# Two-layer transformer trunk with mixed attention, gating and squared-ReLU MLP

A Trainium2 kernel in Tile, and a series of changes to it. Each change is traced through the code, then its result is given.

Weight pieces stream from HBM through four `raw` tiles; `split_one` turns each into a rounded `hi` and a remainder `lo`, and every projection sums three matmul products of such halves in PSUM. Per layer, `MIX_ORDER` walks value, query-key and gate pieces, while attention work is queued as `units` and run a few at a time between them. The softmax heads subtract a row maximum, the `att_c` heads build their weights from cumulative log terms, and the results meet in `oT`, are gated into `mg` and are added to `xres`. The MLP accumulates its down projection in the four banks of `acc2`; the last layer does so in token-major form and ends with the final norm. All cross-engine order comes from tracked tile dependencies and from slot reuse within each tag.

## The inputs

The reference program's inputs, by name, type and shape:

~~~text
x: float32 [1, 256, 1024]
norm_mix: float32 [2, 1024]
w_in: float32 [2, 1024, 7680]
w_out_a: float32 [2, 256, 1024]
w_out_b: float32 [2, 384, 1024]
w_out_c: float32 [2, 384, 1024]
w_o: float32 [2, 1024, 1024]
norm_mlp: float32 [2, 1024]
w_up: float32 [2, 1024, 4096]
w_down: float32 [2, 4096, 1024]
norm_final: float32 [1024]
~~~

## The kernel

This version passes the check below.

~~~python
import math
from contextlib import ExitStack
import numpy as np
import concourse.bass as bass
import concourse.tile as tile
from concourse import mybir
from concourse._compat import with_exitstack
F32 = mybir.dt.float32
F32R = mybir.dt.float32r
AF = mybir.ActivationFunctionType
ALU = mybir.AluOpType
P = 128
D = 1024
KT = D // P
S = 256
DEPTH = 2
DH = 64
N_A, N_B, N_C = 12, 6, 6
N_HEADS = N_A + N_B + N_C
MIX = N_HEADS * DH
D_FF = 4 * D
EPS = 1e-6
NEG = -1e30
SCALE = DH ** -0.5
PIECES = 140
RAW_BUFS = 4
W_BUFS = 6
AHEAD = 3
T_BUFS = 2
WPRI = 300
RPRI = 1000
NPRI = 0
QK_BUFS = 6
WK = 5
WARM = 11
START = "w0 x0 w0 x1 w1 x2 w1 x3 w2 x4 x5 w3 x6 x7".split()
NORM_ACT = False
TAIL = 4
SKEW = 2
UNIT_RATE = {"v": 2, "qk": 1, "g": 2}
SWAP = [8, 9, 10, 11, 12, 13, 14, 15, 0, 1, 2, 3, 4, 5, 6, 7] + list(range(16, 32))
QK_A = [[0, 2, 4], [1, 3, 5]]
QK_B = [6, 7, 8]
QK_C = [9, 10, 11]
MIX_ORDER = [("v", 0), ("v", 1), ("v", 2), ("qk", 9), ("qk", 0), ("qk", 2), ("qk", 4), ("g", 0), ("qk", 10), ("qk", 1),
             ("qk", 3), ("qk", 5), ("g", 1), ("qk", 11), ("qk", 6), ("qk", 7), ("g", 2), ("qk", 8), ("g", 3), ("g", 4),
             ("g", 5), ("g", 6), ("g", 7)]
MIX_LEN = {"v": 4, "qk": 2, "g": 3}
ATT_AFTER = {("qk", 4): ("a", 0), ("qk", 5): ("a", 1), ("qk", 9): ("c", 0), ("qk", 10): ("c", 1), ("qk", 11): ("c", 2),
             ("qk", 6): ("b", 0), ("qk", 7): ("b", 1), ("qk", 8): ("b", 2)}
@with_exitstack
def trunk(ctx: ExitStack, tc: tile.TileContext, w, x, norms, gfin, consts, out):
    nc = tc.nc
    pe, dve, act, pool = nc.tensor, nc.vector, nc.scalar, nc.gpsimd
    cp = ctx.enter_context(tc.tile_pool(name="cp", bufs=1))
    sp = ctx.enter_context(tc.tile_pool(name="sp", bufs=1))
    ps = ctx.enter_context(tc.tile_pool(name="ps", bufs=1, space=bass.MemoryType.PSUM))
    act.preload_act_table_set("natural_log_exp_and_others")
    uid = [0]
    def T(tag, shape, bufs, dt=F32):
        uid[0] += 1
        return sp.tile(shape, dt, tag=tag, name=f"{tag}_{uid[0]}", bufs=bufs)
    def PS(tag, shape, bufs):
        uid[0] += 1
        return ps.tile(shape, F32, tag=tag, name=f"{tag}_{uid[0]}", bufs=bufs)
    def mm_bank():
        return PS("mm", [P, 512], 2)
    def s_bank():
        return PS("s", [P, 2, 512], 2)
    def t_bank():
        return PS("t", [P, 512], 2)
    raw = {}
    parts = {}
    def load(n, cuts=1):
        t = T("raw", [P, 1024], RAW_BUFS)
        c = 1024 // cuts
        raw[n] = t
        for i in range(cuts):
            nc.sync.dma_start(t[:, i * c:(i + 1) * c], w[n][:, i * c:(i + 1) * c])
            yield
    def split(n):
        for i in range(n, min(n + 1 + AHEAD, DEPTH * PIECES)):
            if i not in parts:
                with tc.high_priority(offset=WPRI):
                    split_one(i)
        return parts[n]
    def split_one(n):
        if n not in raw:
            for _ in load(n):
                pass
        r = raw[n]
        hi = T("wh", [P, 1024], W_BUFS, F32R)
        lo = T("wl", [P, 1024], W_BUFS, F32R)
        step = 512 if n < 2 else 1024
        for c in range(0, 1024, step):
            act.activation(hi[:, c:c + step], r[:, c:c + step], AF.Copy)
            dve.tensor_tensor(lo[:, c:c + step], r[:, c:c + step], hi[:, c:c + step].bitcast(F32), op=ALU.subtract)
        parts[n] = (hi, lo)
    xres = cp.tile([P, KT, S], F32, name="xres")
    cst = {}
    def const(k, src, q):
        cst[k] = cp.tile(list(src.shape), F32, name=f"c_{k}")
        q.dma_start(cst[k], src)
    ones = cp.tile([P, P], F32, name="ones")
    pool.memset(ones, 1.0)
    warm = t_bank()
    for _ in range(WARM):
        pe.matmul(warm[:, 0:P], ones, ones, start=True, stop=True)
    const("norms", norms, nc.scalar)
    head = [load(0, 2), load(1, 2), load(2), load(3)]
    for o in START:
        if o[0] == "x":
            nc.sync.dma_start(xres[:, int(o[1])], x[:, int(o[1])])
        else:
            next(head[int(o[1])])
    for k in ("ident", "rope", "maskA", "maskB"):
        const(k, consts[k], nc.sync)
    tri_raw = T("wk", [P, 2, P], WK)
    nc.sync.dma_start(tri_raw, consts["tri"])
    ident = cst["ident"]
    mhalf = cp.tile([P, 2], F32, name="mhalf")
    pool.memset(mhalf, -0.5)
    tri = cp.tile([P, 2, P], F32R, name="tri")
    act.activation(tri, tri_raw, AF.Copy)
    negtri, negones = tri[:, 0], tri[:, 1]
    def hilo_slot():
        return T("hl", [P, 2, KT, S], 2, F32R)
    def norm_split(hl, nrm, d):
        g = cst["norms"][:, nrm, d:d + 1]
        act.activation(hl[:, 0, d], xres[:, d], AF.Copy, scale=g)
        dve.scalar_tensor_tensor(hl[:, 1, d], xres[:, d], g, hl[:, 0, d].bitcast(F32),
                                 op0=ALU.mult, op1=ALU.subtract)
    def sumsq(d, acc):
        if d == 0:
            act.activation(acc, xres[:, d], AF.Square)
        else:
            sq = T("sq", [P, S], 3)
            act.activation(sq, xres[:, d], AF.Square)
            pool.tensor_tensor(acc, acc, sq, op=ALU.add)
    def rms_cols(acc):
        p = t_bank()
        for h in range(2):
            pe.matmul(p[:, h:h + 1], acc[:, h * P:(h + 1) * P], ones[:, 0:1], start=True, stop=True)
        r = T("rc", [P, 2], 8)
        dve.tensor_scalar(r, p[:, 0:2], 1.0 / D, EPS, op0=ALU.mult, op1=ALU.add)
        rc = T("rc", [P, 2], 8)
        pool.tensor_tensor(rc, r, mhalf, op=ALU.pow)
        return rc
    def bcast(rc):
        dg = T("sq", [P, 2, P], 3)
        for h in range(2):
            dve.tensor_scalar(dg[:, h], ident, rc[:, h:h + 1], None, op0=ALU.mult)
        p = t_bank()
        pe.matmul(p[:, 0:S], ones, dg.rearrange("p a b -> p (a b)"), start=True, stop=True)
        return p[:, 0:S]
    def proj(dst, n, hl, nk=KT, first=True, last=True, koff=0, woff=0):
        hi, lo = split(n)
        for k in range(nk):
            c = (woff + k) * P
            a = (first and k == 0)
            z = (last and k == nk - 1)
            pe.matmul(dst, lo[:, c:c + P], hl[:, 0, koff + k], start=a, stop=False, skip_group_check=True)
            pe.matmul(dst, hi[:, c:c + P], hl[:, 0, koff + k], start=False, stop=False, skip_group_check=True)
            pe.matmul(dst, hi[:, c:c + P], hl[:, 1, koff + k], start=False, stop=z, skip_group_check=True)
    acc = T("acc", [P, S], 1)
    hl = hilo_slot()
    for d in range(KT):
        norm_split(hl, 0, d)
        if d == 0:
            pool.tensor_tensor(acc, xres[:, d], xres[:, d], op=ALU.mult)
        else:
            sq = T("sq", [P, S], 3)
            pool.tensor_tensor(sq, xres[:, d], xres[:, d], op=ALU.mult)
            pool.tensor_tensor(acc, acc, sq, op=ALU.add)
    for layer in range(DEPTH):
        base = layer * PIECES
        xs = hl
        with tc.high_priority(offset=RPRI):
            rcol = rms_cols(acc)
            Rp = bcast(rcol)
            R = T("R", [P, S], 1)
            act.activation(R, Rp, AF.Copy)
        xh = hilo_slot()
        def normalized():
            for d in range(KT):
                t = T("sq", [P, S], 3)
                g = cst["norms"][:, 2 * layer, d:d + 1]
                dve.scalar_tensor_tensor(t, xres[:, d], g, R, op0=ALU.mult, op1=ALU.mult)
                act.activation(xh[:, 0, d], t, AF.Copy)
                dve.tensor_tensor(xh[:, 1, d], t, xh[:, 0, d].bitcast(F32), op=ALU.subtract)
        V = {}
        def v_chunk(c, n):
            if c == 0:
                pv = [mm_bank(), mm_bank()]
            else:
                sb = s_bank()
                pv = [sb[:, 0], sb[:, 1]]
            for q in range(4):
                hi, lo = split(n + q)
                for kk in range(2):
                    k = 2 * q + kk
                    wsl = slice(kk * 512, kk * 512 + 512)
                    for t in range(2):
                        tsl = slice(t * P, t * P + P)
                        pe.matmul(pv[t], xs[:, 0, k, tsl], lo[:, wsl], start=k == 0, stop=False)
                        pe.matmul(pv[t], xs[:, 0, k, tsl], hi[:, wsl], start=False, stop=False)
                        pe.matmul(pv[t], xs[:, 1, k, tsl], hi[:, wsl], start=False, stop=k == KT - 1)
            V[c] = T("V", [P, 2, 8, 2, DH], 3, F32R)
            for t in range(2):
                p3 = pv[t].rearrange("p (a b) -> p a b", b=DH)
                vh, vl = V[c][:, t, :, 0], V[c][:, t, :, 1]
                act.activation(vh, p3, AF.Copy, scale=rcol[:, t:t + 1])
                dve.scalar_tensor_tensor(vl, p3, rcol[:, t:t + 1], vh.bitcast(F32), op0=ALU.mult, op1=ALU.subtract)
            if c == 0:
                with tc.high_priority(offset=NPRI):
                    normalized()
        QK = {}
        def qk_pair(f, n):
            p = mm_bank()
            proj(p[:, 0:S], n, xh)
            proj(p[:, S:2 * S], n + 1, xh)
            p3 = p.rearrange("p (a b) -> p a b", a=2)
            t = T("qk", [P, 2, S], QK_BUFS)
            if f < 9:
                sh = T("sh", [P, 2, S], T_BUFS)
                dve.stream_shuffle(sh.rearrange("p a b -> p (a b)"), p, SWAP)
                dve.tensor_tensor(t, p3, cst["rope"][:, 0:1].to_broadcast([P, 2, S]), op=ALU.mult)
                dve.tensor_tensor(sh, sh, cst["rope"][:, 1:2].to_broadcast([P, 2, S]), op=ALU.mult)
                dve.tensor_tensor(t, t, sh, op=ALU.add)
            else:
                act.activation(t[:, 0], p3[:, 0], AF.Copy, scale=SCALE)
                act.activation(t[:, 1], p3[:, 1], AF.Copy)
            QK[f] = t
        def scores(dst, f, j, qs, ks):
            t, own = QK[f], slice(j * DH, j * DH + DH)
            pe.matmul(dst, t[own, 0, qs], t[own, 1, ks], start=True, stop=True, skip_group_check=True)
        def scores_t(dst, f, j, qs, ks, first):
            t, own = QK[f], slice(j * DH, j * DH + DH)
            pe.matmul(dst, t[own, 1, ks], t[own, 0, qs], start=first, stop=True, skip_group_check=True)
        oT = hilo_slot()
        last_exp = [None]
        T0, T1, TT = slice(0, P), slice(P, S), slice(0, S)
        def o_head(po, oF, j):
            tmp = T("tmp", [DH, S], 2)
            act.activation(tmp, po[DH:P, 0:S], AF.Copy)
            dve.tensor_tensor(oF[j * DH:(j + 1) * DH], po[0:DH, 0:S], tmp, op=ALU.add)
        def o_split(oF, kt):
            last_exp[0] = act.activation(oT[:, 0, kt], oF, AF.Copy)
            dve.tensor_tensor(oT[:, 1, kt], oF, oT[:, 0, kt].bitcast(F32), op=ALU.subtract)
        def pv_mm(po, head, kt, ph, pl, first, last):
            c, s = divmod(head, 8)
            dst = po[:, 0:S] if kt == 0 else po[:, P:S]
            dl = po[0:DH, 0:S] if kt == 0 else po[0:DH, P:S]
            v = V[c][:, kt, s]
            pe.matmul(dst, v.rearrange("p a b -> p (a b)"), ph, start=first, stop=False, skip_group_check=True)
            pe.matmul(dl, v[:, 0], pl, start=False, stop=last, skip_group_check=True)
        def softmax_rows(dst, src, m, den):
            mn = T("mn", [P, 1], 6)
            dve.tensor_tensor_reduce(out=dst, in0=src, in1=m, scale=-SCALE, scalar=3e38,
                                     op0=ALU.add, op1=ALU.min, accum_out=mn)
            last_exp[0] = act.activation(dst, dst, AF.Exp, bias=mn, scale=-1.0, accum_out=den)
            rec = T("rec", [P, 1], 6)
            dve.reciprocal(rec, den)
            if NORM_ACT:
                act.activation(dst, dst, AF.Copy, scale=rec)
            else:
                dve.tensor_scalar(dst, dst, rec, None, op0=ALU.mult)
        def att_softmax(fs, kt_out, units):
            G = len(fs)
            p0 = {}
            p1 = {}
            mA = cst["maskA"] if G == 3 else cst["maskB"].unsqueeze(1)
            def score():
                den = T("den", [P, 4], 3)
                if G == 3:
                    s0 = s_bank()
                    t0 = T("wk", [P, 2, 3, P], WK)
                    for j in range(2):
                        for g in range(3):
                            scores(s0[:, j, g * P:(g + 1) * P], fs[g], j, T0, T0)
                        softmax_rows(t0[:, j], s0[:, j, 0:384].rearrange("p (a b) -> p a b", a=3),
                                     mA[:, :, T1], den[:, j:j + 1])
                        p0[j] = t0[:, j]
                    for j in range(2):
                        s1 = s_bank()
                        t1 = T("wk", [P, 3, S], WK)
                        sf = s1.rearrange("p a b -> p (a b)")
                        for g in range(3):
                            scores(sf[:, g * S:(g + 1) * S], fs[g], j, T1, TT)
                        softmax_rows(t1, sf[:, 0:768].rearrange("p (a b) -> p a b", a=3), mA, den[:, 2 + j:3 + j])
                        p1[j] = t1
                else:
                    s1 = s_bank()
                    t1 = T("wk", [P, 2, 384], WK)
                    for j in range(2):
                        scores(s1[:, j, 0:S], fs[0], j, T1, TT)
                        scores(s1[:, j, S:384], fs[0], j, T0, T0)
                        softmax_rows(t1[:, j, 0:S], s1[:, j, 0:S], cst["maskB"], den[:, j:j + 1])
                        softmax_rows(t1[:, j, S:384], s1[:, j, S:384], cst["maskB"][:, T1], den[:, 2 + j:3 + j])
                        p1[j] = t1[:, j:j + 1, 0:S]
                        p0[j] = t1[:, j:j + 1, S:384]
            oF = T("oF", [P, S], 2)
            def values(j):
                po = t_bank()
                for g in range(G):
                    tb = t_bank()
                    pe.transpose(tb[:, 0:P], p0[j][:, g], ident)
                    pe.transpose(tb[:, P:2 * P], p1[j][:, g, T0], ident)
                    pe.transpose(tb[:, 2 * P:3 * P], p1[j][:, g, T1], ident)
                    ph = T("ph", [P, 384], 2, F32R)
                    pl = T("pl", [P, 384], 2, F32R)
                    act.activation(ph, tb[:, 0:384], AF.Copy)
                    dve.tensor_tensor(pl, tb[:, 0:384], ph.bitcast(F32), op=ALU.subtract)
                    head = 2 * fs[g] + j
                    pv_mm(po, head, 0, ph[:, 0:S], pl[:, 0:S], g == 0, False)
                    pv_mm(po, head, 1, ph[:, S:384], pl[:, S:384], False, g == G - 1)
                o_head(po, oF, j)
                if j == 1:
                    o_split(oF, kt_out)
            units += [score, lambda: values(0), lambda: values(1)]
        def att_c(i, units):
            f = QK_C[i]
            env = {}
            def hl2(x):
                h = T("wk", [P, 2, 384], WK, F32R)
                l = T("wk", [P, 2, 384], WK, F32R)
                act.activation(h, x, AF.Copy)
                dve.tensor_tensor(l, x, h.bitcast(F32), op=ALU.subtract)
                return h, l
            def diag(x):
                return [x[:, j].rearrange("p (b c) -> p b c", b=3)[:, 0:3:2] for j in range(2)]
            def strict(x):
                for y in diag(x):
                    pool.affine_select(y, y, pattern=[[0, 2], [1, P]], compare_op=ALU.is_gt, fill=0.0,
                                       base=0, channel_multiplier=-1)
            def logs():
                st = s_bank()
                for j in range(2):
                    scores_t(st[:, j, 0:S], f, j, TT, T0, True)
                    scores_t(st[:, j, S:384], f, j, T1, T1, False)
                z = st[:, :, 0:384]
                ab = T("wk", [P, 2, 384], WK)
                act.activation(ab, z, AF.Abs)
                act.activation(ab, ab, AF.Exp, scale=-1.0)
                act.activation(ab, ab, AF.Ln, bias=1.0)
                dve.scalar_tensor_tensor(ab, z, 0.0, ab, op0=ALU.max, op1=ALU.add)
                strict(ab)
                h, l = hl2(ab)
                for j in range(2):
                    for n, x in enumerate((h, l)):
                        pe.matmul(st[:, j, 0:S], negtri, x[:, j, 0:S], start=False, stop=n == 1, skip_group_check=True)
                        pe.matmul(st[:, j, S:384], negtri, x[:, j, S:384], start=False, stop=n == 1, skip_group_check=True)
                    for n, x in enumerate((h, l)):
                        pe.matmul(st[:, j, P:S], negones, x[:, j, S:384], start=False, stop=n == 1, skip_group_check=True)
                a = T("wk", [P, 2, 384], WK)
                last_exp[0] = act.activation(a, z, AF.Exp)
                strict(a)
                env["a"] = hl2(a)
            def values():
                h, l = env["a"]
                oF = T("oF", [P, S], 2)
                for j in range(2):
                    po = t_bank()
                    pv_mm(po, 2 * f + j, 0, h[:, j, 0:S], l[:, j, 0:S], True, False)
                    pv_mm(po, 2 * f + j, 1, h[:, j, S:384], l[:, j, S:384], False, True)
                    o_head(po, oF, j)
                o_split(oF, 5 + i)
            units += [logs, values]
        G = [T("ga", [P, 3, S], KT) for _ in range(KT)]
        def gate_tile(d, n):
            gf = G[d].rearrange("p a b -> p (a b)")
            for b0, nb in ((0, 2), (2, 1)):
                p = mm_bank()
                for b in range(nb):
                    proj(p[:, b * S:(b + 1) * S], n + b0 + b, xh)
                act.activation(gf[:, b0 * S:(b0 + nb) * S], p[:, 0:nb * S], AF.Copy)
        units = []
        def run_units(k):
            for _ in range(k):
                if units:
                    units.pop(0)()
        n = base
        for kind, i in MIX_ORDER:
            {"v": v_chunk, "qk": qk_pair, "g": gate_tile}[kind](i, n)
            n += MIX_LEN[kind]
            group, u = ATT_AFTER.get((kind, i), (None, 0))
            if group == "a":
                att_softmax(QK_A[u], u, units)
            elif group == "b":
                att_softmax([QK_B[u]], 2 + u, units)
            elif group == "c":
                att_c(u, units)
            run_units(UNIT_RATE[kind])
        run_units(len(units))
        with tc.issue_after(last_exp[0].ins):
            for d in range(KT):
                s = act.activation(G[d], G[d], AF.Sigmoid)
        if layer < DEPTH - 1:
            with tc.issue_after(s.ins):
                act.preload_act_table_set("natural_log_exp_and_others")
        mg = hilo_slot()
        for d in range(KT):
            n = base + 60 + d
            st = s_bank()
            sf = st.rearrange("p a b -> p (a b)")
            proj(sf[:, 0:S], n, oT, nk=2, koff=0, woff=0)
            proj(sf[:, S:2 * S], n, oT, nk=3, koff=2, woff=2)
            proj(sf[:, 2 * S:3 * S], n, oT, nk=3, koff=5, woff=5)
            m3 = T("wk", [P, 3, S], WK)
            m3f = m3.rearrange("p a b -> p (a b)")
            dve.tensor_tensor(m3f, sf[:, 0:3 * S], G[d].rearrange("p a b -> p (a b)"), op=ALU.mult)
            dve.tensor_tensor(m3[:, 0], m3[:, 0], m3[:, 1], op=ALU.add)
            dve.tensor_tensor(m3[:, 0], m3[:, 0], m3[:, 2], op=ALU.add)
            act.activation(mg[:, 0, d], m3[:, 0], AF.Copy)
            dve.tensor_tensor(mg[:, 1, d], m3[:, 0], mg[:, 0, d].bitcast(F32), op=ALU.subtract)
        acc = T("acc", [P, S], 1)
        hl = hilo_slot()
        for d in range(KT):
            p = mm_bank() if d % 2 else t_bank()
            proj(p[:, 0:S], base + 68 + d, mg)
            dve.tensor_tensor(xres[:, d], xres[:, d], p[:, 0:S], op=ALU.add)
            norm_split(hl, 2 * layer + 1, d)
            sumsq(d, acc)
        rcol = rms_cols(acc)
        if layer < DEPTH - 1:
            R2 = T("tmp", [P, S], 2)
            act.activation(R2, bcast(rcol), AF.Square)
        n = base + 76
        acc2 = [s_bank(), s_bank()]
        def down_dst(d):
            return acc2[d % 2][:, d // 2 % 2, d // 4 * S:(d // 4 + 1) * S]
        npairs = D_FF // P // 2
        us = {}
        npc = {}
        seq = []
        for i in range(npairs + 1):
            if i < npairs:
                seq += [("u", 2 * i), ("u", 2 * i + 1)]
            if i > 0:
                seq += [("d", 2 * i - 2), ("d", 2 * i - 1)]
        for s_ in seq:
            npc[s_] = n
            n += 1
        def up_pair(i):
            p = mm_bank()
            proj(p[:, 0:S], npc["u", 2 * i], hl)
            proj(p[:, S:2 * S], npc["u", 2 * i + 1], hl)
            s1 = T("wk", [P, 512], WK)
            act.activation(s1, p, AF.Relu)
            u = T("wk", [P, 512], WK)
            act.activation(u, s1, AF.Square)
            uh = T("ga", [P, 2, S], KT, F32R)
            ul = T("ga", [P, 2, S], KT, F32R)
            dve.tensor_copy(uh.rearrange("p a b -> p (a b)"), u)
            dve.tensor_tensor(ul.rearrange("p a b -> p (a b)"), u, uh.rearrange("p a b -> p (a b)").bitcast(F32), op=ALU.subtract)
            us[i] = (uh, ul)
        def down(j, d):
            hi, lo = split(npc["d", j])
            uh, ul = us[j // 2]
            a = j == 0 and d < 4
            z = j == 2 * npairs - 1
            dst = down_dst(d)
            c = slice(d * P, d * P + P)
            pe.matmul(dst, lo[:, c], uh[:, j % 2], start=a, stop=False, skip_group_check=True)
            pe.matmul(dst, hi[:, c], uh[:, j % 2], start=False, stop=False, skip_group_check=True)
            pe.matmul(dst, hi[:, c], ul[:, j % 2], start=False, stop=z, skip_group_check=True)
        last = layer == DEPTH - 1
        if last:
            xn, x2, y2 = [[[v[:, t, h] for h in range(2)] for t in range(2)]
                          for v in (T("V", [P, 2, 2, 512], 3) for _ in range(3))]
            gb = [T("wk", [P, 512], WK) for h in range(2)]
            for h in range(2):
                nc.sync.dma_start(gb[h], gfin[:, h * 512:(h + 1) * 512])
            for t in range(2):
                for h in range(2):
                    tb = t_bank()
                    for d in range(4):
                        pe.transpose(tb[:, d * P:(d + 1) * P], xres[:, 4 * h + d, t * P:(t + 1) * P], ident)
                    dve.tensor_copy(xn[t][h], tb)
            r2 = T("rc", [P, 2], 8)
            dve.tensor_tensor(r2, rcol, rcol, op=ALU.mult)
        def down_nat(j, t, h):
            hi, lo = split(npc["d", j])
            uh, ul = us[j // 2]
            dst = acc2[h][:, t]
            c = slice(h * 512, h * 512 + 512)
            k = slice(t * P, t * P + P)
            pe.matmul(dst, uh[:, j % 2, k], lo[:, c], start=j == 0, stop=False)
            pe.matmul(dst, uh[:, j % 2, k], hi[:, c], start=False, stop=False)
            pe.matmul(dst, ul[:, j % 2, k], hi[:, c], start=False, stop=j == 2 * npairs - 1)
        groups = [(t, h) for t in range(2) for h in range(2)] if last else [(d,) for d in range(KT)]
        one = down_nat if last else down
        body = 2 * npairs - TAIL
        for i in range(npairs + 1):
            if i < npairs:
                up_pair(i)
            for j in (2 * i - 2, 2 * i - 1):
                if 0 <= j < body:
                    for g in groups:
                        one(j, *g)
        if last:
            ss = T("ss", [P, 2, 2], 1)
            e0 = [T("rc", [P, 1], 8) for t in range(2)]
            e1 = [T("rc", [P, 1], 8) for t in range(2)]
            rf = [T("rc", [P, 1], 8) for t in range(2)]
            def finish(t):
                act.activation(xn[t][0], y2[t][0], AF.Copy, scale=rf[t])
                nc.sync.dma_start(out[t * P:(t + 1) * P, 0:512], xn[t][0])
                dve.tensor_scalar(xn[t][1], y2[t][1], rf[t], None, op0=ALU.mult)
                nc.scalar.dma_start(out[t * P:(t + 1) * P, 512:1024], xn[t][1])
            for i, (t, h) in enumerate(groups):
                if i == 0:
                    for j in range(body, 2 * npairs - 2):
                        one(j, t, h)
                if i + 1 < len(groups):
                    for j in range(body, 2 * npairs - 2):
                        one(j, *groups[i + 1])
                for j in range(2 * npairs - 2, 2 * npairs):
                    one(j, t, h)
                dve.scalar_tensor_tensor(x2[t][h], acc2[h][:, t], r2[:, t:t + 1], xn[t][h], op0=ALU.mult, op1=ALU.add)
                sq = T("wk", [P, 512], WK)
                act.activation(sq, x2[t][h], AF.Square, accum_out=ss[:, t, h:h + 1])
                dve.tensor_tensor(y2[t][h], x2[t][h], gb[h], op=ALU.mult)
                if h == 0:
                    dve.tensor_scalar(e0[t], ss[:, t, 0:1], 1.0 / D, EPS, op0=ALU.mult, op1=ALU.add)
                    if t == 1:
                        finish(0)
                else:
                    dve.scalar_tensor_tensor(e1[t], ss[:, t, 1:2], 1.0 / D, e0[t], op0=ALU.mult, op1=ALU.add)
                    pool.tensor_tensor(rf[t], e1[t], mhalf[:, 0:1], op=ALU.pow)
            finish(1)
            continue
        acc = T("acc", [P, S], 1)
        hl = hilo_slot()
        for d in range(KT):
            if d == 0:
                for e in range(SKEW):
                    for j in range(body, 2 * npairs - 2):
                        down(j, e)
            if d + SKEW < KT:
                for j in range(body, 2 * npairs - 2):
                    down(j, d + SKEW)
            for j in range(2 * npairs - 2, 2 * npairs):
                down(j, d)
            tmp = T("sq", [P, S], 3)
            dve.tensor_tensor(tmp, down_dst(d), R2, op=ALU.mult)
            dve.tensor_tensor(xres[:, d], xres[:, d], tmp, op=ALU.add)
            norm_split(hl, 2 * layer + 2, d)
            sumsq(d, acc)
def constants():
    c = {}
    c["ident"] = np.eye(P, dtype=np.float32)
    pos = np.arange(S, dtype=np.float32)
    rd = DH // 4
    inv = np.exp((-math.log(500000.0) * np.arange(0, rd, 2, dtype=np.float32) / rd).astype(np.float32)).astype(np.float32)
    ang = (pos[:, None] * inv[None, :]).astype(np.float32)
    cos, sin = np.cos(ang.astype(np.float64)), np.sin(ang.astype(np.float64))
    C = np.ones((DH, S))
    Sn = np.zeros((DH, S))
    C[0:rd // 2] = cos.T
    C[rd // 2:rd] = cos.T
    Sn[0:rd // 2] = -sin.T
    Sn[rd // 2:rd] = sin.T
    c["rope"] = np.stack([np.concatenate([C, C]), np.concatenate([Sn, Sn])], axis=1).astype(np.float32)
    i = np.arange(S)
    dist = i[:, None] - i[None, :]
    ok = [(dist >= 0) & (dist <= 128), (dist >= 0) & (dist % 4 == 0), (dist >= 0) & (dist % 16 == 0)]
    m = [np.where(o, 0.0, NEG).astype(np.float32) for o in ok]
    c["maskA"] = np.stack([a[P:] for a in m], axis=1)
    c["maskB"] = np.where(dist >= 0, 0.0, NEG).astype(np.float32)[P:]
    a = np.arange(P)
    c["tri"] = np.stack([np.where(a[:, None] >= a[None, :], -1.0, 0.0), -np.ones((P, P))], axis=1).astype(np.float32)
    return c
def weight_pieces(w_in, w_out_a, w_out_b, w_out_c, w_o, w_up, w_down):
    out = np.empty((DEPTH * PIECES, P, 1024), np.float32)
    def cols(w, f):
        return w[:, f * P:(f + 1) * P].reshape(KT, P, P).transpose(1, 0, 2).reshape(P, 1024)
    for layer in range(DEPTH):
        n = layer * PIECES
        wi = w_in[layer]
        wv = wi[:, 2 * MIX:3 * MIX].reshape(KT // 2, 2, P, 3, 512)
        def vcols(c):
            return wv[:, :, :, c].transpose(0, 2, 1, 3).reshape(4, P, 1024)
        gw = wi[:, 3 * MIX:]
        for kind, i in MIX_ORDER:
            if kind == "v":
                out[n:n + 4] = vcols(i)
            elif kind == "qk":
                out[n] = cols(wi[:, :MIX], i)
                out[n + 1] = cols(wi[:, MIX:2 * MIX], i)
            else:
                for b in range(3):
                    out[n + b] = cols(gw[:, b * D:(b + 1) * D], i)
            n += MIX_LEN[kind]
        wy = np.concatenate([w_out_a[layer], w_out_b[layer], w_out_c[layer]], axis=0)
        for d in range(KT):
            out[n] = cols(wy, d)
            n += 1
        for d in range(KT):
            out[n] = cols(w_o[layer], d)
            n += 1
        npairs = D_FF // P // 2
        for i in range(npairs + 1):
            if i < npairs:
                for j in (2 * i, 2 * i + 1):
                    out[n] = cols(w_up[layer], j)
                    n += 1
            if i > 0:
                for j in (2 * i - 2, 2 * i - 1):
                    out[n] = w_down[layer][j * P:(j + 1) * P]
                    n += 1
    return out
def kernel(**inputs):
    import concourse.bacc as _bacc
    from concourse.bass_utils import run_bass_kernel_spmd as _run
    a = {k: np.asarray(v) for k, v in inputs.items()}
    arrays = {
        "w": weight_pieces(a["w_in"], a["w_out_a"], a["w_out_b"], a["w_out_c"], a["w_o"], a["w_up"], a["w_down"]),
        "x": a["x"][0].T.reshape(KT, P, S).transpose(1, 0, 2),
        "norms": np.stack([v.reshape(KT, P).T for l in range(DEPTH) for v in (a["norm_mix"][l], a["norm_mlp"][l])], axis=1),
        "gfin": a["norm_final"],
    }
    arrays.update(constants())
    nc = _bacc.Bacc("TRN2", target_bir_lowering=False, num_devices=1)
    feeds, aps = {}, {}
    for name, v in arrays.items():
        v = np.ascontiguousarray(v)
        feeds[f"in_{name}_dram"] = v
        aps[name] = nc.dram_tensor(f"in_{name}_dram", v.shape, mybir.dt.from_np(v.dtype), kind="ExternalInput").ap()
    out = nc.dram_tensor("out_0_dram", (S, D), F32, kind="ExternalOutput").ap()
    with tile.TileContext(nc, schedule_with_timeline_sim=True) as tc:
        trunk(tc, aps["w"], aps["x"], aps["norms"], aps["gfin"].partition_broadcast(P), {k: aps[k] for k in constants()}, out)
    r = _run(nc, [feeds], core_ids=[0])
    got = r.results[0]["out_0_dram"]
    return got.reshape(1, S, D)
~~~

## The check

Each version is built for the chip and then run in the instruction-level simulator with its race detector on. The run must end, and the outputs must be finite and agree with the reference within bounds. A version can fail by a data race (a PSUM bank conflict among them), a semaphore race, a deadlock, NaN or inf, wrong values, a read of memory that it has not written, or a refusal by the build. The simulator fills memory that was never written with NaN and refuses most reads of bytes that still belong to an earlier tile. Tile gives a tile its slot at its first write; tiles of one tag take their slots in the order in which the code first writes them, while other ready work may be reordered; a deadlock over slots is found when the kernel is built.

## Change 1, to the kernel above

~~~diff
--- before.py
+++ after.py
@@ -32,8 +32,6 @@
 NPRI = 0
 QK_BUFS = 6
 WK = 5
-WARM = 11
-START = "w0 x0 w0 x1 w1 x2 w1 x3 w2 x4 x5 w3 x6 x7".split()
 NORM_ACT = False
 TAIL = 4
 SKEW = 2
@@ -101,23 +99,19 @@
     def const(k, src, q):
         cst[k] = cp.tile(list(src.shape), F32, name=f"c_{k}")
         q.dma_start(cst[k], src)
-    ones = cp.tile([P, P], F32, name="ones")
-    pool.memset(ones, 1.0)
-    warm = t_bank()
-    for _ in range(WARM):
-        pe.matmul(warm[:, 0:P], ones, ones, start=True, stop=True)
     const("norms", norms, nc.scalar)
     head = [load(0, 2), load(1, 2), load(2), load(3)]
-    for o in START:
-        if o[0] == "x":
-            nc.sync.dma_start(xres[:, int(o[1])], x[:, int(o[1])])
-        else:
-            next(head[int(o[1])])
+    for d in range(KT):
+        nc.sync.dma_start(xres[:, d], x[:, d])
+        for _ in head[d // 2]:
+            break
     for k in ("ident", "rope", "maskA", "maskB"):
         const(k, consts[k], nc.sync)
     tri_raw = T("wk", [P, 2, P], WK)
     nc.sync.dma_start(tri_raw, consts["tri"])
     ident = cst["ident"]
+    ones = cp.tile([P, P], F32, name="ones")
+    pool.memset(ones, 1.0)
     mhalf = cp.tile([P, 2], F32, name="mhalf")
     pool.memset(mhalf, -0.5)
     tri = cp.tile([P, 2, P], F32R, name="tri")
@@ -166,12 +160,7 @@
     hl = hilo_slot()
     for d in range(KT):
         norm_split(hl, 0, d)
-        if d == 0:
-            pool.tensor_tensor(acc, xres[:, d], xres[:, d], op=ALU.mult)
-        else:
-            sq = T("sq", [P, S], 3)
-            pool.tensor_tensor(sq, xres[:, d], xres[:, d], op=ALU.mult)
-            pool.tensor_tensor(acc, acc, sq, op=ALU.add)
+        sumsq(d, acc)
     for layer in range(DEPTH):
         base = layer * PIECES
         xs = hl
@@ -500,14 +489,9 @@
                         one(j, *g)
         if last:
             ss = T("ss", [P, 2, 2], 1)
-            e0 = [T("rc", [P, 1], 8) for t in range(2)]
-            e1 = [T("rc", [P, 1], 8) for t in range(2)]
-            rf = [T("rc", [P, 1], 8) for t in range(2)]
-            def finish(t):
-                act.activation(xn[t][0], y2[t][0], AF.Copy, scale=rf[t])
-                nc.sync.dma_start(out[t * P:(t + 1) * P, 0:512], xn[t][0])
-                dve.tensor_scalar(xn[t][1], y2[t][1], rf[t], None, op0=ALU.mult)
-                nc.scalar.dma_start(out[t * P:(t + 1) * P, 512:1024], xn[t][1])
+            e0 = T("rc", [P, 2], 4)
+            e1 = T("rc", [P, 2], 4)
+            rf = T("rc", [P, 2], 4)
             for i, (t, h) in enumerate(groups):
                 if i == 0:
                     for j in range(body, 2 * npairs - 2):
@@ -517,18 +501,21 @@
                         one(j, *groups[i + 1])
                 for j in range(2 * npairs - 2, 2 * npairs):
                     one(j, t, h)
-                dve.scalar_tensor_tensor(x2[t][h], acc2[h][:, t], r2[:, t:t + 1], xn[t][h], op0=ALU.mult, op1=ALU.add)
-                sq = T("wk", [P, 512], WK)
-                act.activation(sq, x2[t][h], AF.Square, accum_out=ss[:, t, h:h + 1])
-                dve.tensor_tensor(y2[t][h], x2[t][h], gb[h], op=ALU.mult)
+                c = slice(h * 512, h * 512 + 512)
+                dve.scalar_tensor_tensor(x2[t][h], acc2[t][:, h], r2[:, t:t + 1], xn[t][h],
+                                         op0=ALU.mult, op1=ALU.add)
+                act.activation(xn[t][h], x2[t][h], AF.Square, accum_out=ss[:, t, h:h + 1])
+                dve.tensor_tensor(x2[t][h], x2[t][h], gb[h], op=ALU.mult)
                 if h == 0:
-                    dve.tensor_scalar(e0[t], ss[:, t, 0:1], 1.0 / D, EPS, op0=ALU.mult, op1=ALU.add)
-                    if t == 1:
-                        finish(0)
+                    dve.tensor_scalar(e0[:, t:t + 1], ss[:, t, 0:1], 1.0 / D, EPS, op0=ALU.mult, op1=ALU.add)
                 else:
-                    dve.scalar_tensor_tensor(e1[t], ss[:, t, 1:2], 1.0 / D, e0[t], op0=ALU.mult, op1=ALU.add)
-                    pool.tensor_tensor(rf[t], e1[t], mhalf[:, 0:1], op=ALU.pow)
-            finish(1)
+                    dve.scalar_tensor_tensor(e1[:, t:t + 1], ss[:, t, 1:2], 1.0 / D, e0[:, t:t + 1],
+                                             op0=ALU.mult, op1=ALU.add)
+                    pool.tensor_tensor(rf[:, t:t + 1], e1[:, t:t + 1], mhalf[:, 0:1], op=ALU.pow)
+                    act.activation(xn[t][0], x2[t][0], AF.Copy, scale=rf[:, t:t + 1])
+                    dve.tensor_scalar(xn[t][1], x2[t][1], rf[:, t:t + 1], None, op0=ALU.mult)
+                    nc.sync.dma_start(out[t * P:(t + 1) * P, 0:512], xn[t][0])
+                    nc.scalar.dma_start(out[t * P:(t + 1) * P, 512:1024], xn[t][1])
             continue
         acc = T("acc", [P, S], 1)
         hl = hilo_slot()
~~~

The start-up is simplified, and the last layer's tail drops `finish`, squares into `xn`, scales `x2` in place, keeps its scalars in two-column `rc` tiles and indexes `acc2` as `acc2[t][:, h]`. Two things are to be checked: whether the tail reads for each `(t, h)` the half of `acc2` that `down_nat` accumulated, and whether four `rc` slots cover all `rc` tiles live together.

`down_nat` sets `dst = acc2[h][:, t]`, and the new tail reads `acc2[t][:, h]`. For (0, 0) and (1, 1) the two are one region. For `t = 0`, `h = 1` the sums stand in `acc2[1][:, 0]`, while the tail reads `acc2[0][:, 1]`. That region belongs to `t = 1`, `h = 0` and holds its sums only for `j` up to 29. The values would be wrong, but this fault shows only in a kernel that has been built.

`rms_cols` takes two tiles with `T("rc", [P, 2], 8)` on each of its four calls, and `r2 = T("rc", [P, 2], 8)` is the ninth. All come from the pool `sp`, where one tag owns one set of slots, so every tile of the tag must name the same count. The tenth, `e0 = T("rc", [P, 2], 4)`, names four for a tag that has eight.

How many `rc` tiles are live together does not enter. `T` hands the count to `sp.tile`, which refuses it while layer 1 is being traced, before the swapped read is reached.

Verdict: the build refuses it.

Result: the version was refused by the build.

~~~text
AssertionError: In a pool, same tags must have the same bufs, align_bytes and offset, but bufs 4 != 8 or align_bytes 32 != 32 or offset None != None for rc
  line 619, in kernel: trunk(tc, aps["w"], aps["x"], aps["norms"], aps["gfin"].partition_broadcast(P), {k: aps[k] for k in constants()}, out)
  line 492, in trunk: e0 = T("rc", [P, 2], 4)
  line 60, in T: return sp.tile(shape, dt, tag=tag, name=f"{tag}_{uid[0]}", bufs=bufs)
~~~

## Change 2, to the kernel above

~~~diff
--- before.py
+++ after.py
@@ -32,8 +32,6 @@
 NPRI = 0
 QK_BUFS = 6
 WK = 5
-WARM = 11
-START = "w0 x0 w0 x1 w1 x2 w1 x3 w2 x4 x5 w3 x6 x7".split()
 NORM_ACT = False
 TAIL = 4
 SKEW = 2
@@ -42,8 +40,8 @@
 QK_A = [[0, 2, 4], [1, 3, 5]]
 QK_B = [6, 7, 8]
 QK_C = [9, 10, 11]
-MIX_ORDER = [("v", 0), ("v", 1), ("v", 2), ("qk", 9), ("qk", 0), ("qk", 2), ("qk", 4), ("g", 0), ("qk", 10), ("qk", 1),
-             ("qk", 3), ("qk", 5), ("g", 1), ("qk", 11), ("qk", 6), ("qk", 7), ("g", 2), ("qk", 8), ("g", 3), ("g", 4),
+MIX_ORDER = [("v", 0), ("v", 1), ("v", 2), ("qk", 0), ("qk", 2), ("qk", 4), ("qk", 1), ("g", 0), ("qk", 3), ("qk", 5),
+             ("qk", 9), ("g", 1), ("qk", 10), ("qk", 11), ("qk", 6), ("g", 2), ("qk", 7), ("qk", 8), ("g", 3), ("g", 4),
              ("g", 5), ("g", 6), ("g", 7)]
 MIX_LEN = {"v": 4, "qk": 2, "g": 3}
 ATT_AFTER = {("qk", 4): ("a", 0), ("qk", 5): ("a", 1), ("qk", 9): ("c", 0), ("qk", 10): ("c", 1), ("qk", 11): ("c", 2),
@@ -101,23 +99,19 @@
     def const(k, src, q):
         cst[k] = cp.tile(list(src.shape), F32, name=f"c_{k}")
         q.dma_start(cst[k], src)
-    ones = cp.tile([P, P], F32, name="ones")
-    pool.memset(ones, 1.0)
-    warm = t_bank()
-    for _ in range(WARM):
-        pe.matmul(warm[:, 0:P], ones, ones, start=True, stop=True)
     const("norms", norms, nc.scalar)
     head = [load(0, 2), load(1, 2), load(2), load(3)]
-    for o in START:
-        if o[0] == "x":
-            nc.sync.dma_start(xres[:, int(o[1])], x[:, int(o[1])])
-        else:
-            next(head[int(o[1])])
+    for d in range(KT):
+        nc.sync.dma_start(xres[:, d], x[:, d])
+        for _ in head[d // 2]:
+            break
     for k in ("ident", "rope", "maskA", "maskB"):
         const(k, consts[k], nc.sync)
     tri_raw = T("wk", [P, 2, P], WK)
     nc.sync.dma_start(tri_raw, consts["tri"])
     ident = cst["ident"]
+    ones = cp.tile([P, P], F32, name="ones")
+    pool.memset(ones, 1.0)
     mhalf = cp.tile([P, 2], F32, name="mhalf")
     pool.memset(mhalf, -0.5)
     tri = cp.tile([P, 2, P], F32R, name="tri")
@@ -166,12 +160,7 @@
     hl = hilo_slot()
     for d in range(KT):
         norm_split(hl, 0, d)
-        if d == 0:
-            pool.tensor_tensor(acc, xres[:, d], xres[:, d], op=ALU.mult)
-        else:
-            sq = T("sq", [P, S], 3)
-            pool.tensor_tensor(sq, xres[:, d], xres[:, d], op=ALU.mult)
-            pool.tensor_tensor(acc, acc, sq, op=ALU.add)
+        sumsq(d, acc)
     for layer in range(DEPTH):
         base = layer * PIECES
         xs = hl
~~~

The start-up is simplified, and `MIX_ORDER` moves the first two attention groups ahead of the `att_c` heads. Two things are to be checked: whether each queued `score` and `logs` unit gets its `QK` and `wk` tiles within `QK_BUFS` and `WK` slots without a circular wait, and whether the loop over `head` issues both halves of pieces 0 and 1.

`("qk", 4)` queues group 0, and its rate of 1 runs that `score` at once, reading tiles 0, 2 and 4. `("qk", 5)` stores the sixth tile and runs group 1's `score`, which reads 1, 3 and 5. Only then do 9, 10, 11, 6, 7 and 8 take the slots of 0, 2, 4, 1, 3 and 5.

In `wk`, a three-member `score` holds three of five slots, one until `values(0)` and two until `values(1)`. For group 1 that unit runs under `("g", 1)`, just before the first `logs`. `logs` writes six tiles: `ab`, `h`, `l`, `a` and the pair from `hl2(a)`. The sixth can take the slot of `ab`, last read by the first `hl2`. Each `att_c` head's `values` runs before the next `logs`. Every release thus rests on earlier code, and no circle closes.

The list `head` keeps its generators across `break`, and `d // 2` advances each twice. For pieces 0 and 1 the two advances issue columns 0 to 511 and 512 to 1023.

Verdict: it passes the check.

Result: the version passed the check.

## Change 3, on top of change 2

~~~diff
--- before.py
+++ after.py
@@ -40,8 +40,8 @@
 QK_A = [[0, 2, 4], [1, 3, 5]]
 QK_B = [6, 7, 8]
 QK_C = [9, 10, 11]
-MIX_ORDER = [("v", 0), ("v", 1), ("v", 2), ("qk", 0), ("qk", 2), ("qk", 4), ("qk", 1), ("g", 0), ("qk", 3), ("qk", 5),
-             ("qk", 9), ("g", 1), ("qk", 10), ("qk", 11), ("qk", 6), ("g", 2), ("qk", 7), ("qk", 8), ("g", 3), ("g", 4),
+MIX_ORDER = [("v", 0), ("v", 1), ("v", 2), ("qk", 9), ("qk", 0), ("qk", 2), ("qk", 4), ("g", 0), ("qk", 10), ("qk", 1),
+             ("qk", 3), ("qk", 5), ("g", 1), ("qk", 11), ("qk", 6), ("qk", 7), ("g", 2), ("qk", 8), ("g", 3), ("g", 4),
              ("g", 5), ("g", 6), ("g", 7)]
 MIX_LEN = {"v": 4, "qk": 2, "g": 3}
 ATT_AFTER = {("qk", 4): ("a", 0), ("qk", 5): ("a", 1), ("qk", 9): ("c", 0), ("qk", 10): ("c", 1), ("qk", 11): ("c", 2),
@@ -489,6 +489,7 @@
                         one(j, *g)
         if last:
             ss = T("ss", [P, 2, 2], 1)
+            y2 = [[T("qk", [P, 512], QK_BUFS) for h in range(2)] for t in range(2)]
             e0 = [T("rc", [P, 1], 8) for t in range(2)]
             e1 = [T("rc", [P, 1], 8) for t in range(2)]
             rf = [T("rc", [P, 1], 8) for t in range(2)]
~~~

`MIX_ORDER` returns to the interleaved order, and the last layer's `y2` becomes four tiles of tag `qk` in place of views of a `V` tile. Two things are to be checked: whether every `qk` slot that `y2` takes has been released by its attention readers, and whether the queued units read each `QK` tile before the restored order needs its slot.

Each `y2` tile is `[P, 512]` in F32, the size of an attention tile `[P, 2, S]`. Its first write is `dve.tensor_tensor(y2[t][h], x2[t][h], gb[h], op=ALU.mult)` in the tail. The attention tiles are read by the matmuls of `scores` and `scores_t`, called from queued units, and `run_units(len(units))` empties that queue before the `Sigmoid` calls. Every slot `y2` takes is released by those earlier matmuls. Four tiles in six slots ask nothing of one another before `finish` reads them.

In the restored order tiles 9, 0, 2, 4, 10 and 1 fill the six slots. The queue is empty when `("qk", 9)`, `("qk", 4)` and `("qk", 10)` add their units, so the `logs` of 9, the `score` of 0, 2 and 4 and the `logs` of 10 each run at once. Tiles 3 and 5 then take the slots of 9 and 0. `("qk", 5)` runs the `score` of 1, 3 and 5 at once, so 11, 6, 7 and 8 take the slots of 2, 4, 10 and 1, all already read.

Verdict: it passes the check.

Result: the version passed the check.

## Change 4, on top of change 3

~~~diff
--- before.py
+++ after.py
@@ -417,7 +417,7 @@
         n = base + 76
         acc2 = [s_bank(), s_bank()]
         def down_dst(d):
-            return acc2[d % 2][:, d // 2 % 2, d // 4 * S:(d // 4 + 1) * S]
+            return acc2[d // 4][:, (d % 4) // 2, (d % 2) * S:(d % 2) * S + S]
         npairs = D_FF // P // 2
         us = {}
         npc = {}
@@ -446,7 +446,7 @@
         def down(j, d):
             hi, lo = split(npc["d", j])
             uh, ul = us[j // 2]
-            a = j == 0 and d < 4
+            a = j == 0 and d % 2 == 0
             z = j == 2 * npairs - 1
             dst = down_dst(d)
             c = slice(d * P, d * P + P)
@@ -489,7 +489,6 @@
                         one(j, *g)
         if last:
             ss = T("ss", [P, 2, 2], 1)
-            y2 = [[T("qk", [P, 512], QK_BUFS) for h in range(2)] for t in range(2)]
             e0 = [T("rc", [P, 1], 8) for t in range(2)]
             e1 = [T("rc", [P, 1], 8) for t in range(2)]
             rf = [T("rc", [P, 1], 8) for t in range(2)]
~~~

`down_dst` places neighbouring values of `d` in one bank of `acc2`, the `start` flag in `down` follows even `d`, and `y2` returns to its `V` tile. Two things are to be checked: whether each bank's only `start` matmul precedes every other accumulation into that bank, and whether the skewed tail reads each `down_dst(d)` complete while its bank neighbour still accumulates.

Each half of an `s_bank` tile is 512 F32, one 2 KiB bank, so `d` pairs (0, 1), (2, 3), (4, 5) and (6, 7) share the four banks. At `j == 0` the groups run in order of `d`, and the even member issues first with `start=a`. The Trainium skill, page "PSUM — Partial Sum Buffer", states that this clears the written-bits of the whole bank, and that a matmul without the flag overwrites where the bit is clear and adds where it is set. The odd member's first matmul therefore overwrites its 256 columns, and its later ones add. `a` needs `j == 0`, so each bank is cleared once, ahead of its neighbour's sums. Accesses to one bank of a tile are kept in code order.

In the tail, `down(30, d)` and `down(31, d)` precede `dve.tensor_tensor(tmp, down_dst(d), R2, op=ALU.mult)`, so all 32 values of `j` are in. For `d = 0`, the neighbour's `j` 30 and 31 follow that read in code and wait for it. A Vector read changes no bits, so the neighbour goes on adding correctly.

Verdict: it passes the check.

Result: the version passed the check.

## Change 5, on top of change 3

~~~diff
--- before.py
+++ after.py
@@ -466,12 +466,12 @@
                     for d in range(4):
                         pe.transpose(tb[:, d * P:(d + 1) * P], xres[:, 4 * h + d, t * P:(t + 1) * P], ident)
                     dve.tensor_copy(xn[t][h], tb)
-            r2 = T("rc", [P, 2], 8)
+            r2 = T("rc", [P, 2], 4)
             dve.tensor_tensor(r2, rcol, rcol, op=ALU.mult)
         def down_nat(j, t, h):
             hi, lo = split(npc["d", j])
             uh, ul = us[j // 2]
-            dst = acc2[h][:, t]
+            dst = acc2[t][:, h]
             c = slice(h * 512, h * 512 + 512)
             k = slice(t * P, t * P + P)
             pe.matmul(dst, uh[:, j % 2, k], lo[:, c], start=j == 0, stop=False)
@@ -489,7 +489,6 @@
                         one(j, *g)
         if last:
             ss = T("ss", [P, 2, 2], 1)
-            y2 = [[T("qk", [P, 512], QK_BUFS) for h in range(2)] for t in range(2)]
             e0 = [T("rc", [P, 1], 8) for t in range(2)]
             e1 = [T("rc", [P, 1], 8) for t in range(2)]
             rf = [T("rc", [P, 1], 8) for t in range(2)]
~~~

`down_nat` now writes `acc2[t][:, h]`, `r2` is requested with four `rc` buffers, and `y2` returns to its `V` tile. Two things are to be checked: whether four `rc` buffers on `r2` agree with the other `rc` tiles and their lifetimes, and whether the tail's `scalar_tensor_tensor` reads for each `(t, h)` the region of `acc2` that `down_nat` accumulated.

`rms_cols` takes `r = T("rc", [P, 2], 8)` and `rc = T("rc", [P, 2], 8)`. It is called twice per layer, so eight `rc` tiles with a count of 8 exist before `r2`. All come from the pool `sp`, where one tag owns one set of slots, and every tile of the tag must name the same count. `r2 = T("rc", [P, 2], 4)`, the ninth, names four. Lifetimes do not enter: `T` passes the count to `sp.tile`, which refuses the mismatch while the `if last:` block is being traced.

`down_nat` now accumulates (`t`, `h`) in `acc2[t][:, h]`, and the tail's `scalar_tensor_tensor` reads `acc2[h][:, t]`. For (0, 0) and (1, 1) they agree. For `t = 0`, `h = 1` the sums stand in `acc2[0][:, 1]`, and the read takes `acc2[1][:, 0]`, where `t = 1`, `h = 0` has only its sums up to `j = 29`.

This second fault would give wrong values in a built kernel. The `rc` count is met first, because `r2` is created before any call of `down_nat` is traced.

Verdict: the build refuses it.

Result: the version was refused by the build.

~~~text
AssertionError: In a pool, same tags must have the same bufs, align_bytes and offset, but bufs 4 != 8 or align_bytes 32 != 32 or offset None != None for rc
  line 621, in kernel: trunk(tc, aps["w"], aps["x"], aps["norms"], aps["gfin"].partition_broadcast(P), {k: aps[k] for k in constants()}, out)
  line 469, in trunk: r2 = T("rc", [P, 2], 4)
  line 60, in T: return sp.tile(shape, dt, tag=tag, name=f"{tag}_{uid[0]}", bufs=bufs)
~~~

## Change 6, on top of change 3

~~~diff
--- before.py
+++ after.py
@@ -201,8 +201,7 @@
                 act.activation(vh, p3, AF.Copy, scale=rcol[:, t:t + 1])
                 dve.scalar_tensor_tensor(vl, p3, rcol[:, t:t + 1], vh.bitcast(F32), op0=ALU.mult, op1=ALU.subtract)
             if c == 0:
-                with tc.high_priority(offset=NPRI):
-                    normalized()
+                normalized()
         QK = {}
         def qk_pair(f, n):
             p = mm_bank()
@@ -234,7 +233,7 @@
             act.activation(tmp, po[DH:P, 0:S], AF.Copy)
             dve.tensor_tensor(oF[j * DH:(j + 1) * DH], po[0:DH, 0:S], tmp, op=ALU.add)
         def o_split(oF, kt):
-            last_exp[0] = act.activation(oT[:, 0, kt], oF, AF.Copy)
+            act.activation(oT[:, 0, kt], oF, AF.Copy)
             dve.tensor_tensor(oT[:, 1, kt], oF, oT[:, 0, kt].bitcast(F32), op=ALU.subtract)
         def pv_mm(po, head, kt, ph, pl, first, last):
             c, s = divmod(head, 8)
@@ -489,7 +488,6 @@
                         one(j, *g)
         if last:
             ss = T("ss", [P, 2, 2], 1)
-            y2 = [[T("qk", [P, 512], QK_BUFS) for h in range(2)] for t in range(2)]
             e0 = [T("rc", [P, 1], 8) for t in range(2)]
             e1 = [T("rc", [P, 1], 8) for t in range(2)]
             rf = [T("rc", [P, 1], 8) for t in range(2)]
~~~

`normalized()` runs without its `high_priority` block, `o_split` no longer updates `last_exp`, and `y2` returns to its `V` tile. Two things are to be checked: whether ordering the `Sigmoid` calls only after the last recorded `Exp` leaves every activation its right table set and operands, and whether `normalized()` still obtains its `sq` slots and fills `xh` before `proj` reads it.

`last_exp` is now set by `softmax_rows` and `logs`. The last `score` in the queue, that of `("b", 2)`, records the final `Exp`, and the `Sigmoid` calls issue behind it. What follows it in the queue on ScalarE, in `values`, `o_head` and `o_split`, is `AF.Copy`. The Trainium skill, page "ScalarE: Activation LUTs", states that copy is in every table set and that the compiler back end puts a load before every activation that needs one. Each activation so gets its table wherever it lands. `G[d]` is written by `gate_tile` and `oT` by `o_split`; both keep their tracked dependencies, and moving the ordering edge from the last `o_split` copy back to an `Exp` that this copy depends on adds no wait.

`normalized()` takes eight `sq` tiles in three slots. Each `t` is read by the `act.activation` and the `dve.tensor_tensor` of its own trip, so for its slot the fourth tile waits only on the first trip. Those two calls write `xh[:, 0, d]` and `xh[:, 1, d]` during `v_chunk(0, n)`, ahead of every `qk_pair`. The matmuls of `proj` wait on these writes by their data dependency, which priority does not alter.

Verdict: it passes the check.

Result: the version passed the check.
